# A change to a kernel

A Trainium2 kernel in Tile for eight cores. Each change is traced through the code before it is run; then its result is given, and at the end why.

## The inputs

From the reference program:

~~~python
D_MODEL = 1024
BATCH = 1
SEQ = 1024
DEPTH = 1
CHUNK = 64
MIX_WIDTH = D_MODEL
ATTN_WIDTH = MIX_WIDTH // 2
LRU_WIDTH = MIX_WIDTH - ATTN_WIDTH
ATTN_HEAD_DIM = 64
ATTN_HEADS = ATTN_WIDTH // (2 * ATTN_HEAD_DIM)
LRU_BLOCKS = 8
LRU_BLOCK_DIM = LRU_WIDTH // LRU_BLOCKS
CONV_WIDTH = 4
LRU_C = 8.0
Q_BLOCK = 128
IN_COLS = 3 * ATTN_WIDTH + 2 * LRU_WIDTH
PEER_HEADS = 8
PEER_N_KEYS = 128
PEER_N_EXPERTS = PEER_N_KEYS * PEER_N_KEYS
PEER_QUERY_DIM = 256
PEER_HALF = PEER_QUERY_DIM // 2
PEER_TOPK = 16
PEER_BLOCK = 128
EPS = 1e-6
kernel_name = "hybrid_diffattn_rglru_peer"
_drawn_inputs = setup_float32
def setup_float32(seed: int = 0) -> dict:
    key = jax.random.key(0)
    ks = jax.random.split(key, 24)
    f32 = jnp.float32
    L, D = DEPTH, D_MODEL
    nrm = lambda k, shape, s: jax.random.normal(k, shape, f32) * s
    a8 = jax.random.uniform(ks[14], (L, LRU_WIDTH), f32, 0.9, 0.999)
    a = a8 ** (1.0 / LRU_C)
    return {
        "x": jax.random.normal(ks[0], (BATCH, SEQ, D), f32),
        "norm1_g": 1.0 + nrm(ks[1], (L, D), 0.02),
        "w_in": nrm(ks[2], (L, D, IN_COLS), D ** -0.5),
        "lambda_q1": nrm(ks[3], (L, ATTN_HEAD_DIM), 0.1),
        "lambda_k1": nrm(ks[4], (L, ATTN_HEAD_DIM), 0.1),
        "lambda_q2": nrm(ks[5], (L, ATTN_HEAD_DIM), 0.1),
        "lambda_k2": nrm(ks[6], (L, ATTN_HEAD_DIM), 0.1),
        "subln_g": 1.0 + nrm(ks[7], (L, 2 * ATTN_HEAD_DIM), 0.02),
        "conv_w": nrm(ks[8], (L, CONV_WIDTH, LRU_WIDTH), CONV_WIDTH ** -0.5),
        "conv_b": nrm(ks[9], (L, LRU_WIDTH), 0.01),
        "w_rec_gate": nrm(ks[10], (L, LRU_BLOCKS, LRU_BLOCK_DIM, LRU_BLOCK_DIM), LRU_BLOCK_DIM ** -0.5),
        "b_rec_gate": nrm(ks[11], (L, LRU_WIDTH), 0.01),
        "w_in_gate": nrm(ks[12], (L, LRU_BLOCKS, LRU_BLOCK_DIM, LRU_BLOCK_DIM), LRU_BLOCK_DIM ** -0.5),
        "b_in_gate": nrm(ks[13], (L, LRU_WIDTH), 0.01),
        "lru_lambda": jnp.log(a) - jnp.log1p(-a),
        "w_out": nrm(ks[15], (L, MIX_WIDTH, D), MIX_WIDTH ** -0.5),
        "norm2_g": 1.0 + nrm(ks[16], (L, D), 0.02),
        "w_query": nrm(ks[17], (L, D, PEER_HEADS * PEER_QUERY_DIM), D ** -0.5),
        "sub_keys_1": nrm(ks[18], (L, PEER_N_KEYS, PEER_HALF), PEER_HALF ** -0.5),
        "sub_keys_2": nrm(ks[19], (L, PEER_N_KEYS, PEER_HALF), PEER_HALF ** -0.5),
        "expert_down": nrm(ks[20], (L, PEER_N_EXPERTS, D), D ** -0.5),
        "expert_up": nrm(ks[21], (L, PEER_N_EXPERTS, D), (PEER_HEADS * PEER_TOPK) ** -0.5),
        "norm_f_g": 1.0 + nrm(ks[22], (D,), 0.02),
    }
def setup_float32(seed=0):
    import zlib
    import numpy as np
    out = dict(_drawn_inputs(seed))
    spreads = {}
    factors = {'lambda_q1': 4.082,
     'lambda_k1': 3.011,
     'lambda_q2': 55.874,
     'subln_g': 5.137,
     'conv_b': 2.784,
     'b_rec_gate': 64.0,
     'b_in_gate': 64.0,
     'norm2_g': 8.0,
     'norm_f_g': 7.911}
    for name, (base, spread) in spreads.items():
        noise = np.random.default_rng([zlib.crc32(name.encode()), seed]).standard_normal(out[name].shape)
        drawn = base * np.exp(spread * noise) if base else spread * noise
        out[name] = __import__('jax').numpy.asarray(drawn.astype(out[name].dtype))
    for name, factor in factors.items():
        out[name] = (out[name] * factor).astype(out[name].dtype)
    return out
def setup_inputs():
    return {k: jnp.asarray(v).astype(jnp.bfloat16) for k, v in setup_float32(0).items()}
~~~

## The kernel

This version passes the check below. Parts that the changes do not touch are left out, as marked.

~~~python
import numpy as np
import concourse.bass as bass
import concourse.tile as tile
from concourse import masks, mybir
AF = mybir.ActivationFunctionType
ALU = mybir.AluOpType
AX = mybir.AxisListType
BF = mybir.dt.bfloat16
F32 = mybir.dt.float32
I32 = mybir.dt.int32
GROUPS = [list(range(8))]
EPS = 1e-6
LAMBDA_INIT = 0.8 - 0.6
LOWEST = -3.4028234663852886e38
STAIR = [(0, 1, 16), (1, 1, 8), (2, 1, 5), (3, 1, 4), (4, 1, 3), (5, 3, 2), (8, 8, 1)]
NCAND = 50
def input_shard_spec():
    ax = ("core_a", "core_b", "hbm")
    return {
        "x": (None, ax, None),
        "w_rec_gate": (None, ax, None, None),
        "w_in_gate": (None, ax, None, None),
# ... lines 23 to 30 left out
def kernel(tc, ins, outs, dbg=None):
    nc = tc.nc
    dbg = dbg or {}
    PE, DVE, ACT, POOL, SP = nc.tensor, nc.vector, nc.scalar, nc.gpsimd, nc.sync
    pid = nc.vector.partition_id()
    ins = {k: v[tuple(slice(None) for _ in v.shape)] for k, v in ins.items()}
# ... lines 37 to 46 left out
    ):
        def T(shape, dt, name, tag=None, pool=P):
            return pool.tile(shape, dt, name=name, tag=tag or name)
        def Z(zone, kb, shape, dt, name):
            return zone.tile(shape, dt, name=name, offset=kb * 1024)
        def bank(shape, dt, b, name):
            return PS.tile(shape, dt, name=name, offset=b * 2048)
        SYNC = mybir.DependencyInfo(mybir.DependencyClass.Sync, mybir.DependencyReason.DATA)
        NOSYNC = mybir.DependencyInfo(mybir.DependencyClass.NoSync, mybir.DependencyReason.DATA)
        chain = []
        def bulk(out, in_, window=3):
            d = SP.dma_start(out=out, in_=in_)
            if len(chain) >= window:
                tc.add_manual_dep(d.ins, chain[-window].ins.name, SYNC, reason="bounded backlog of bulk loads")
            chain.append(d)
# ... lines 62 to 68 left out
        w_lru = T([128, 8, 1024], BF, "w_lru", "R16a")
        w_qkv = T([128, 8, 1536], BF, "w_qkv", "R32a")
        wj = w_in.rearrange("(j p) c -> p j c", p=128)
        for j in range(8):
            bulk(w_qkv[:, j, 0:1024], wj[:, j, 0:1024], window=5)
        for j in range(8):
            bulk(w_lru[:, j, :], wj[:, j, 1536:2560], window=4)
        for j in range(0, 8, 2):
            bulk(w_qkv[:, j:j + 2, 1024:1536], wj[:, j:j + 2, 1024:1536])
        idb = T([128, 128], BF, "idb")
        masks.make_identity(nc, idb[:])
        POOL.dma_start(out=vec2[0:4, 0:64], in_=ins["conv_w"][0])
        POOL.dma_start(out=vec2[4:5, 0:64], in_=ins["conv_b"])
        POOL.dma_start(out=vec2[5:6, 0:64], in_=ins["b_rec_gate"])
        POOL.dma_start(out=vec2[6:7, 0:64], in_=ins["b_in_gate"])
        POOL.dma_start(out=vec2[7:8, 0:64], in_=ins["lru_lambda"])
        wz = Z(Z1, 8, [128, 512], BF, "wz")
        DVE.memset(wz[:], 0.0)
# ... lines 87 to 89 left out
        DVE.memset(blkX[:], 0.0)
        for hf in range(2):
            cs = slice(64 * hf, 64 * hf + 64)
            POOL.dma_start(out=blkA[cs, cs], in_=ins["w_rec_gate"][0, 0])
            POOL.dma_start(out=blkX[cs, cs], in_=ins["w_in_gate"][0, 0])
        mtab = T([2, 2, 4, 64], BF, "mtab")
        POOL.memset(mtab[:], 0.0)
        POOL.affine_select(out=mtab[:], in_=mtab[:], pattern=[[2, 2], [-1, 4], [0, 64]], base=0, channel_multiplier=1, compare_op=ALU.is_ge, fill=-1e30)
        for n, k in enumerate(("lambda_q1", "lambda_k1", "lambda_q2", "lambda_k2")):
            POOL.dma_start(out=vec2[8 + n:9 + n, 0:64], in_=ins[k])
        POOL.dma_start(out=vec[16:17, :], in_=ins["subln_g"])
        POOL.dma_start(out=vec[8:16, :], in_=ins["norm2_g"].rearrange("o (j p) -> (o j) p", p=128))
        gf8 = T([8, 128], BF, "gf8")
        POOL.dma_start(out=gf8[:], in_=ins["norm_f_g"].rearrange("(c e) -> c e", e=128))
        sk = T([128, 2, 128], BF, "sk")
        POOL.dma_start(out=sk[:, 0, :], in_=ins["sub_keys_1"][0])
        POOL.dma_start(out=sk[:, 1, :], in_=ins["sub_keys_2"][0])
        qoh = T([2, 128], BF, "qoh")
        POOL.memset(qoh[:], 1.0)
        POOL.affine_select(out=qoh[:], in_=qoh[:], pattern=[[1, 128]], base=0, channel_multiplier=-64, compare_op=ALU.is_ge, fill=0.0)
        POOL.affine_select(out=qoh[:], in_=qoh[:], pattern=[[-1, 128]], base=63, channel_multiplier=64, compare_op=ALU.is_ge, fill=0.0)
        io32 = T([128, 128], I32, "io32")
        POOL.iota(io32[:], pattern=[[1, 128]], base=0, channel_multiplier=0)
        iob = T([128, 128, 16], BF, "iob")
        POOL.iota(iob[:], pattern=[[1, 128], [0, 16]], base=0, channel_multiplier=0, allow_small_or_imprecise_dtypes=True)
        w_out = Z(Z2, 0, [128, 8, 1024], BF, "w_out")
        wq = T([128, 8, 2048], BF, "wq", "R32a")
        downT = T([128, 8, 2048], BF, "downT")
        dr = [T([128, 2, 1024], BF, f"dr{i}", "qa" if i % 2 == 0 else "qb", pool=Q)[:] for i in range(4)]
        drB = T([128, 8, 1024], BF, "drB", "R16a")
        dr += [drB[:, 2 * i:2 * i + 2, :] for i in range(4)]
        for i in range(8):
            for k in range(2):
                bulk(dr[i][:, k, :], ins["expert_down"][0][256 * i + 128 * k:256 * i + 128 * k + 128, :])
        for j in (4, 5, 6, 7, 0, 1, 2, 3):
            bulk(w_out[:, j, :], ins["w_out"][0][128 * j:128 * j + 128, :])
        for n in range(2):
            for j in range(8):
                bulk(wq[:, j, 1024 * n:1024 * n + 1024], ins["w_query"][0][128 * j:128 * j + 128, 1024 * n:1024 * n + 1024])
        dts = {}
        def dt_pe(i):
            dts[i] = bank([128, 8, 128], BF, (0, 1, 3, 4)[i % 4], f"dt{i}")
            for j in range(8):
                PE.transpose(dts[i][:, j, :], dr[i // 2][:, i % 2, 128 * j:128 * j + 128], idb[:])
        def dt_ev(i):
            if i % 2:
                ACT.activation(downT[:, :, 128 * i:128 * i + 128], dts[i][:], AF.Copy)
            else:
                DVE.tensor_copy(downT[:, :, 128 * i:128 * i + 128], dts[i][:])
        def dt_tile(i):
            dt_pe(i)
            dt_ev(i)
        def rsqrt(out_, in_, scale, bias, tmp):
            ln = ACT.activation(tmp, in_, AF.Ln, scale=scale, bias=bias)
            ACT.activation(out_, tmp, AF.Exp, scale=-0.5)
            return ln
# ... lines 146 to 150 left out
        DVE.memset(lnhalf[:], float(np.log(0.5)))
        def a2a(*pairs):
            with tc.collective(replica_groups=GROUPS, shared_outs=[d_ for d_, _ in pairs], sems=1) as cc:
                (r,) = cc.sems
                inc = 0
                for d_, s_ in pairs:
                    inc += cc.remote_dma_broadcast_einops(d_, s_, remote_sem=r, rearrange="R p S f -> S p R f")
                cc.wait_inc(r, inc, acquire=[d_ for d_, _ in pairs])
# ... lines 159 to 162 left out
        xsq = Z(Z1, 26, [128, 1024], BF, "xsq")
        wps = bank([128, 512], F32, 7, "wps")
        def warm(n):
            for _ in range(n):
                PE.matmul(wps[:], lhsT=wz[:, 0:128], rhs=wz[:], start=True, stop=True)
        warm(4)
        vps = bank([128, 512], BF, 6, "vps")
        PE.transpose(vps[:, 0:8], vec[0:8, :], idb[0:8, 0:8])
        warm(7)
        vT = T([128, 17], F32, "vT")
        ACT.activation(xsq[:, 0:512], x_own[:, 0:512], AF.Square, accum_out=st1[:, 0:1])
        DVE.scalar_tensor_tensor(out=xsq[:, 512:1024], in0=x_own[:, 512:1024], scalar=1.0, in1=x_own[:, 512:1024], op0=ALU.mult, op1=ALU.mult, accum_out=st1[:, 1:2])
        DVE.tensor_tensor(out=st1[:, 2:3], in0=st1[:, 0:1], in1=st1[:, 1:2], op=ALU.add)
# ... lines 176 to 179 left out
        PJ = [bank([128, 4, 128], F32, b, f"PJ{b}") for b in range(4)]
        VP = bank([128, 512], F32, 6, "VP")
        xtp = bank([128, 8, 128], BF, 5, "xtp")
        xT = Z(Z1, 2, [128, 8, 128], BF, "xT")
        for hf in range(2):
            js = slice(4 * hf, 4 * hf + 4)
            for j in range(4 * hf, 4 * hf + 4):
                PE.transpose(xtp[:, j, :], xs[:, 128 * j:128 * j + 128], idb[:])
            warm(2)
            DVE.tensor_tensor(out=xT[:, js, :], in0=xtp[:, js, :], in1=vT[:, js].unsqueeze(2).to_broadcast([128, 4, 128]), op=ALU.mult)
        def proj(w, b0, j):
            for m in range(8):
                PE.matmul(PJ[b0 + m // 4][:, m % 4, :], lhsT=w[:, j, 128 * m:128 * m + 128], rhs=xT[:, j, :], start=j == 0 and m % 4 == 0, stop=j == 7 and m % 4 == 3)
# ... lines 193 to 198 left out
        vs_ = Z(Z1, 12, [128, 4, 2, 128], BF, "vs_")
# ... lines 200 to 204 left out
        vr = Z(Z1, 18, [128, 8, 128], BF, "vr")
# ... lines 206 to 223 left out
        DVE.tensor_tensor(out=ab[:, 1:2], in0=ab[:, 0:1], in1=lv, op=ALU.max)
        lp = T([128, 2], F32, "lp")
        DVE.tensor_tensor(out=lp[:], in0=vL[:, 8:12:2], in1=vL[:, 9:12:2], op=ALU.mult)
# ... lines 227 to 235 left out
        oT = {0: oa[:, 0], 1: oa[:, 1], 3: oa[:, 3], 2: ob2[:]}
        def at_s(t):
            nk = 256 * (t + 1)
            for m in range(2):
                S[t, m] = bank([128, nk], F32, sbank[t][m], f"S{t}{m}")[:]
                ms = slice(64 * m, 64 * m + 64)
                for c0 in range(0, nk, 512):
                    c1 = min(nk, c0 + 512)
                    PE.matmul(S[t, m][:, c0:c1], lhsT=qsel[ms, t, :], rhs=kr[ms].rearrange("p r f -> p (r f)")[:, c0:c1], start=True, stop=c1 < nk)
                PE.matmul(S[t, m][:, nk - 256:nk], lhsT=qoh[:], rhs=mrow[:], start=False, stop=True)
        def at_m(t):
            for m in range(2):
                DVE.tensor_reduce(out=nm[:, m, t:t + 1], in_=S[t, m], axis=AX.X, op=ALU.max, negate=True)
        def at_e(t, m):
            nk = 256 * (t + 1)
            pb[t, m] = T([128, 1024], BF, "pb%d" % m, ("qc", "qd")[m], pool=Q)
            ACT.activation(pb[t, m][:, 0:nk], S[t, m], AF.Exp, bias=nm[:, m, t:t + 1], accum_out=nm[:, 2 + m, t:t + 1])
        def at_c(t):
            nk = 256 * (t + 1)
            DVE.reciprocal(nm[:, 4, t:t + 1], nm[:, 3, t:t + 1])
            DVE.scalar_tensor_tensor(out=nm[:, 5, t:t + 1], in0=nm[:, 2, t:t + 1], scalar=nlam[:], in1=nm[:, 4, t:t + 1], op0=ALU.mult, op1=ALU.mult)
            pc[t] = T([128, 1024], BF, "pc", "fr", pool=Q)
            DVE.scalar_tensor_tensor(out=pc[t][:, 0:nk], in0=pb[t, 1][:, 0:nk], scalar=nm[:, 5, t:t + 1], in1=pb[t, 0][:, 0:nk], op0=ALU.mult, op1=ALU.add)
        def at_t(t):
            nk = 256 * (t + 1)
            pt = bank([128, 1024], BF, 1 if t == 3 else 6, f"pt{t}")
            for k in range(2 * t + 2):
                PE.transpose(pt[:, 128 * k:128 * k + 128], pc[t][:, 128 * k:128 * k + 128], idb[:])
            pcT[t] = Z1.tile([128, nk], BF, name=f"pcT{t}", offset=pcoff[t])
            if t == 3:
                ACT.activation(pcT[t][:, 0:nk], pt[:, 0:nk], AF.Copy)
            else:
                DVE.tensor_copy(pcT[t][:, 0:nk], pt[:, 0:nk])
        def at_q(t):
            on = T([128, 128], BF, "on", pool=Q)
            ACT.activation(on[:], oT[t], AF.Square, accum_out=nm[:, 6, t:t + 1])
        def at_v(t, sq=True):
            for k in range(2 * t + 2):
                PE.matmul(oT[t], lhsT=pcT[t][:, 128 * k:128 * k + 128], rhs=vr[:, k, :], start=k == 0, stop=k == 2 * t + 1)
            if sq:
                at_q(t)
        ACT.activation(ab[:, 2:3], ab[:, 1:2], AF.Exp, scale=-1.0)
        ACT.activation(ab[:, 3:4], ab[:, 2:3], AF.Ln, bias=1.0)
        for j in range(2, 5):
            proj(w_lru, 0, j)
        lps = bank([128, 2], F32, 7, "lps")
        PE.matmul(lps[:], lhsT=onesf[:], rhs=lp[:], start=True, stop=True)
        le = T([128, 2], F32, "le")
        ACT.activation(le[:], lps[:], AF.Exp, scale=0.5)
        c4 = T([128, 1], F32, "c4")
        c4n = T([128, 1], F32, "c4n")
        DVE.scalar_tensor_tensor(out=c4n[:], in0=ab[:, 0:1], scalar=0.0, in1=ab[:, 3:4], op0=ALU.max, op1=ALU.add)
# ... lines 288 to 290 left out
        DVE.scalar_tensor_tensor(out=nlam[:], in0=le[:, 1:2], scalar=-LAMBDA_INIT, in1=le[:, 0:1], op0=ALU.add, op1=ALU.subtract)
        skp = bank([128, 2, 128], BF, 7, "skp")
        for k in range(2):
            PE.transpose(skp[:, k, :], sk[:, k, :], idb[:])
        skT = T([128, 2, 128], BF, "skT")
        DVE.tensor_copy(skT[:], skp[:])
        ACT.preload_act_table_set("exp_and_others")
        for j in range(5, 8):
            if j == 6:
                wps2 = bank([128, 512], F32, 7, 'wps2')
                for _ in range(5):
                    PE.matmul(wps2[:], lhsT=idb[:], rhs=xT[:, 0:4, :], start=True, stop=True)
            proj(w_lru, 0, j)
        DVE.tensor_copy(qsel[:], qr[:].rearrange("p (t z) f -> p t z f", z=2)[:, :, bass.ds(par, 1), :].rearrange("p t z f -> p (t z) f"))
# ... lines 305 to 310 left out
        for z in range(2):
            DVE.tensor_copy(lsx[:, z::2, :], PJ[0][64 * z:64 * z + 64])
            ACT.activation(lsg[:, z::2, :], PJ[1][64 * z:64 * z + 64], AF.Copy)
        lrg = Z(Z1, 29, [64, 8, 128], BF, "lrg")
        a2a((lrx[:, 4:1028].rearrange("p (r f) -> p r f", r=8), lsx[:]), (lrg[:], lsg[:]))
        at_m(1)
        at_e(1, 0)
        at_e(1, 1)
        at_m(3)
        at_e(3, 0)
        at_e(3, 1)
        for j in range(8):
            PE.matmul(VP[:], lhsT=xT[:, j, :], rhs=w_qkv[:, j, 1024:1536], start=j == 0, stop=j == 7)
        ACT.activation(vs_[:], VP[:].rearrange("p (a f) -> p a f", f=128).unsqueeze(2).to_broadcast([128, 4, 2, 128]), AF.Copy)
        a2a((vr[:], vs_[:].rearrange("p a z f -> p (a z) f")))
        at_c(1)
        at_c(3)
        yps = bank([128, 512], F32, 1, "yps")
        gps_ = bank([128, 512], F32, 0, "gps_")
        for hf in range(2):
            ps_ = slice(64 * hf, 64 * hf + 64)
            for t in range(4):
                PE.matmul(yps[ps_, :], lhsT=cw[:, t, :], rhs=lrx[:, 512 * hf + 1 + t:512 * hf + 513 + t], start=t == 0, stop=t == 3)
        for hf in range(2):
            ps_ = slice(64 * hf, 64 * hf + 64)
            PE.matmul(gps_[ps_, :], lhsT=idb[0:64, 0:64], rhs=lrg[:, 4 * hf:4 * hf + 4, :], start=True, stop=True)
        y = Z(Z1, 31, [128, 512], BF, "y")
        DVE.tensor_scalar_add(y[:], yps[:], vL[:, 4:5])
        gt = Z(Z2, 30, [128, 512], F32, "gt")
        ACT.activation(gt[:], gps_[:], AF.Copy)
        at_s(2)
        za = bank([128, 512], F32, 0, "za")
        zi = bank([128, 512], F32, 1, "zi")
        PE.matmul(za[:], lhsT=blkA[:], rhs=y[:], start=True, stop=True)
        PE.matmul(zi[:], lhsT=blkX[:], rhs=y[:], start=True, stop=True)
        at_m(2)
        tr = Z(Z2, 16, [128, 512], F32, "tr")
        ti = Z(Z2, 18, [128, 512], F32, "ti")
        av = Z(Z2, 20, [128, 512], F32, "av")
        tt = Z(Z2, 22, [128, 512], F32, "tt")
        a2 = Z(Z2, 24, [128, 512], F32, "a2")
        gq = Z(Z2, 26, [128, 512], F32, "gq")
        ACT.activation(tr[:], za[:], AF.Tanh, scale=0.5, bias=hb[:, 0:1])
        ACT.activation(ti[:], zi[:], AF.Tanh, scale=0.5, bias=hb[:, 1:2])
        ACT.activation(av[:], tr[:], AF.Exp, scale=c4[:], bias=c4[:])
        ACT.activation(tt[:], tr[:], AF.Tanh, scale=c4n[:], bias=c4n[:])
        at_s(0)
        at_m(0)
        at_t(1)
        at_t(3)
        POOL.tensor_tensor(out=gq[:], in0=gt[:], in1=gt[:], op=ALU.mult)
        POOL.tensor_scalar(gq[:], gq[:], 0.044715, 1.0, op0=ALU.mult, op1=ALU.add)
        POOL.tensor_tensor(out=gq[:], in0=gq[:], in1=gt[:], op=ALU.mult)
        DVE.tensor_tensor(out=a2[:], in0=av[:], in1=av[:], op=ALU.mult)
        DVE.scalar_tensor_tensor(out=tt[:], in0=a2[:], scalar=1.0, in1=tt[:], op0=ALU.add, op1=ALU.mult)
        DVE.tensor_scalar_max(tt[:], tt[:], 1e-12)
# ... lines 367 to 375 left out
        POOL.tensor_tensor(out=gq[:], in0=gq[:], in1=gt[:], op=ALU.mult)
        at_c(0)
        at_t(0)
        dt_pe(0)
        at_c(2)
        at_t(2)
        ACT.activation(tt[:], tt[:], AF.Ln)
        ACT.activation(tt[:], tt[:], AF.Exp, scale=0.5, bias=lnhalf[:])
        at_v(0, False)
        at_v(2, False)
        dt_pe(1)
        at_q(1)
        at_q(3)
        at_q(0)
        at_q(2)
        dt_ev(0)
        DVE.scalar_tensor_tensor(out=ti[:], in0=ti[:], scalar=1.0, in1=y[:], op0=ALU.add, op1=ALU.mult)
        DVE.tensor_tensor(out=nm[:, 0], in0=nm[:, 2], in1=nm[:, 2], op=ALU.mult)
        DVE.tensor_scalar(nm[:, 0], nm[:, 0], EPS, None, op0=ALU.mult)
        dt_pe(2)
        DVE.tensor_tensor(out=ti[:], in0=ti[:], in1=tt[:], op=ALU.mult)
        dt_pe(3)
        hh = Z(Z2, 28, [128, 512], F32, "hh")
        h0 = T([128, 1], F32, "h0")
        lsend = Z(Z1, 20, [64, 8, 128], BF, "lsend")
        def l_out(n):
            ps_ = slice(64 * n, 64 * n + 64)
            eng = DVE if n else POOL
            eng.tensor_tensor(out=lsend[:, 4 * n:4 * n + 4, :].rearrange("p a b -> p (a b)"), in0=hh[ps_, :], in1=gq[ps_, :], op=ALU.mult)
        DVE.scalar_tensor_tensor(out=nm[:, 1], in0=nm[:, 6], scalar=1.0 / 128, in1=nm[:, 0], op0=ALU.mult, op1=ALU.add)
# ... lines 406 to 411 left out
        DVE.tensor_tensor(out=on2[:, 0:2], in0=oa[:, 0:2], in1=nm[:, 1, 0:2].unsqueeze(2).to_broadcast([128, 2, 128]), op=ALU.mult)
# ... lines 413 to 428 left out
        orecv = Z(Z1, 4, [128, 8, 128], BF, "orecv")
        a2a((orecv[:], osend[:].rearrange("p t z f -> p (t z) f")), (lrecv[:], lsend[:]))
        dt_ev(3)
        dt_ev(2)
        for i in range(4, 8):
            dt_tile(i)
        mixL = Z(Z1, 6, [128, 4, 128], BF, "mixL")
        mixA = Z(Z1, 7, [128, 4, 128], BF, "mixA")
        DVE.tensor_copy(mixA[:], orecv[:].rearrange("p (t z) f -> p t z f", z=2)[:, :, bass.ds(par, 1), :].rearrange("p t z f -> p (t z) f"))
        DVE.tensor_copy(mixL[0:64], lrecv[:, 0::2, :])
        DVE.tensor_copy(mixL[64:128], lrecv[:, 1::2, :])
        h = T([128, 1024], F32, "h", "t4")
        sh = T([128, 4], F32, "sh")
        hps = [bank([128, 512], F32, (2, 7)[n], f"hp{n}") for n in range(2)]
        for n in range(2):
            cs = slice(512 * n, 512 * n + 512)
# ... lines 445 to 450 left out
        for i in range(8, 11):
            dt_pe(i)
        for n in range(2):
            cs = slice(512 * n, 512 * n + 512)
            DVE.tensor_tensor(out=h[:, cs], in0=hps[n][:], in1=x_own[:, cs], op=ALU.add)
            hsq = T([128, 512], BF, "hsq", "qd", pool=Q)
            ACT.activation(hsq[:], h[:, cs], AF.Square, accum_out=sh[:, n:n + 1])
        dt_ev(8)
        dt_pe(11)
        DVE.tensor_tensor(out=sh[:, 2:3], in0=sh[:, 0:1], in1=sh[:, 1:2], op=ALU.add)
        rsqrt(sh[:, 3:4], sh[:, 2:3], 1.0 / 1024, epsc[:], sh[:, 2:3])
        dt_ev(9)
        dt_ev(10)
        hn = Z(Z1, 12, [128, 1024], BF, "hn")
        hnT = {j: bank([128, n, 128], BF, bk, f"hnT{j}") for j, n, bk in ((0, 4, 5), (4, 2, 6), (6, 2, 7))}
        xno = T([128, 8, 128], BF, "xno")
        for n in (1, 0):
            DVE.tensor_scalar_mul(hn[:, 512 * n:512 * n + 512], h[:, 512 * n:512 * n + 512], sh[:, 3:4])
        for j0, nj in ((6, 2), (4, 2), (0, 4)):
            for j in range(nj):
                PE.transpose(hnT[j0][:, j, :], hn[:, 128 * (j0 + j):128 * (j0 + j) + 128], idb[:])
        for j in range(6, 8):
            ACT.activation(xno[:, j], hnT[6][:, j - 6], AF.Copy, scale=vT[:, 8 + j:9 + j])
        for j0, nj in ((4, 2), (0, 4)):
            DVE.tensor_tensor(out=xno[:, j0:j0 + nj], in0=hnT[j0][:], in1=vT[:, 8 + j0:8 + j0 + nj].unsqueeze(2).to_broadcast([128, nj, 128]), op=ALU.mult)
        dt_pe(12)
        dt_pe(13)
        dt_ev(11)
        dt_ev(12)
        dt_pe(14)
        dt_ev(13)
        dt_pe(15)
        dt_ev(14)
        dt_ev(15)
        xnT = T([128, 8, 8, 128], BF, "xnT", "R16a")
        with tc.collective(replica_groups=GROUPS, shared_outs=[xnT[:]], sems=1) as cc:
            (r,) = cc.sems
            inc = cc.remote_dma_broadcast_einops(
                xnT[:].rearrange("p r j t -> p r (j t)"), xno[:].rearrange("p j t -> p (j t)"), remote_sem=r, repeat="R p f -> S p R f")
            cc.wait_inc(r, inc, acquire=[xnT[:]])
        hdram = nc.dram_tensor("hdram", [128, 1024], F32)
        SP.dma_start(out=hdram[:, :], in_=h[:])
        hT = T([128, 8, 128], F32, "hT")
        for c in range(8):
            SP.dma_start(out=hT[16 * c:16 * c + 16, :, :], in_=hdram[:, 128 * c:128 * c + 128].rearrange("(u i) e -> i u e", i=16))
        qs = T([128, 16, 128], BF, "qs", "t4")
        sI = Z(Z1, 24, [128, 16, 128], F32, "sI")
        V = T([128, 16, 16], F32, "V")
        def top_keys(l0, l1):
            for l in range(l0, l1):
                DVE.max(out=V[:, l, 0:8], in_=sI[:, l, :])
                DVE.match_replace(out=sI[:, l, :], in_to_replace=V[:, l, 0:8], in_values=sI[:, l, :], imm_value=LOWEST)
                DVE.max(out=V[:, l, 8:16], in_=sI[:, l, :])
        def key_scores(g):
            sps = bank([128, 4, 128], F32, 4 + g, f"sps{g}")
            for k in range(4):
                l = 4 * g + k
                PE.matmul(sps[:, k, :], lhsT=qs[:, l, :], rhs=skT[:, l % 2, :], start=True, stop=True)
            DVE.scalar_tensor_tensor(
                out=sI[:, 4 * g:4 * g + 4, :].bitcast(I32), in0=sps[:].bitcast(I32), scalar=-128,
                in1=io32[:].unsqueeze(1).to_broadcast([128, 4, 128]), op0=ALU.bitwise_and, op1=ALU.bitwise_or)
        for g in range(4):
            qp = bank([128, 4, 128], F32, 4 + g, f"qp{g}")
            for k in range(4):
                for j in range(8):
                    ct = 4 * g + k
                    PE.matmul(qp[:, k, :], lhsT=wq[:, j, 128 * ct:128 * ct + 128], rhs=xno[:, j, :], start=j == 0, stop=j == 7)
            ACT.activation(qs[:, 4 * g:4 * g + 4, :], qp[:], AF.Copy)
            if g:
                key_scores(g - 1)
                if g < 3:
                    top_keys(4 * (g - 1), 4 * g)
        key_scores(3)
        manual.__exit__(None, None, None)
        top_keys(8, 16)
        W = Z(Z2, 0, [128, 16, 8, 8, 16], BF, "W")
        hand = tc.manual_schedule(engines={mybir.EngineType.PE, mybir.EngineType.Activation})
        hand.__enter__()
        todo = [(hf, i) for hf in range(2) for i in range(16)]
        def down(n):
            for hf, i in todo[:n]:
                a = bank([128, 4, 8, 16], F32, 2 + (16 * hf + i) % 6, f"a{hf}{i}")
                for j in range(8):
                    PE.matmul(a[:], lhsT=downT[:, j, 128 * i:128 * i + 128], rhs=xnT[:, :, j, 64 * hf:64 * hf + 64].rearrange("p r (u t) -> p u r t", t=16), start=j == 0, stop=j == 7)
                ACT.activation(W[:, i, 4 * hf:4 * hf + 4], a[:], AF.Gelu_apprx_tanh)
            del todo[:n]
        down(7)
        up = T([128, 16, 1024], BF, "up", "R32a")
        for j in range(16):
            SP.dma_start(out=up[:, j, :], in_=ins["expert_up"][0][128 * j:128 * j + 128, :])
        sel = Z1.tile([128, 8, NCAND], F32, name="sel", offset=16384 + 6400)
        POOL.memset(sel[:], LOWEST)
        gp = Z1.tile([128, 8, NCAND], I32, name="gp", offset=8192)
# ... lines 544 to 546 left out
        cand = Z1.tile([128, 8, NCAND], F32, name="cand", offset=16384)
        ctmp = Z1.tile([128, 8, NCAND], F32, name="ctmp", offset=17984)
        pay = Z1.tile([128, 8, NCAND], I32, name="pay", offset=19584)
# ... lines 550 to 555 left out
        DVE.scalar_tensor_tensor(out=c1[:], in0=c1[:], scalar=0x40000000, in1=c1h[:], op0=ALU.bitwise_or, op1=ALU.bitwise_or)
        DVE.tensor_scalar(c2[:], V2i, 127, 16, op0=ALU.bitwise_and, op1=ALU.logical_shift_left)
        def stair(dst, a_, b_, op):
            off = 0
            for a0, na, nb in STAIR:
                d = dst[:, :, off:off + na * nb].rearrange("p h (a b) -> p h a b", b=nb)
                i0 = a_[:, :, a0:a0 + na].unsqueeze(3).to_broadcast([128, 8, na, nb])
                i1 = b_[:, :, 0:nb].unsqueeze(2).to_broadcast([128, 8, na, nb])
                if na == 1:
                    d, i0, i1 = d[:, :, 0, :], i0[:, :, 0, :], i1[:, :, 0, :]
                if nb == 1:
                    d, i0, i1 = d[:, :, :, 0], i0[:, :, :, 0], i1[:, :, :, 0]
                DVE.tensor_tensor(out=d, in0=i0, in1=i1, op=op)
                off += na * nb
        stair(cand[:], V1, V2, ALU.add)
        stair(pay[:], c1[:], c2[:], ALU.bitwise_or)
        SC = T([128, 8, 16], F32, "SC")
# ... lines 573 to 577 left out
        mxb = SC[:, :, 0:1]
        DVE.tensor_tensor(out=e16[:], in0=SC[:], in1=mxb.to_broadcast([128, 8, 16]), op=ALU.subtract)
        ACT.activation(e16[:], e16[:], AF.Exp)
        rz = T([128, 8], F32, "rz")
        DVE.tensor_reduce(out=rz[:], in_=e16[:], axis=AX.X, op=ALU.add)
        DVE.reciprocal(rz[:], rz[:])
        DVE.tensor_tensor(out=ctmp[:], in0=cand[:], in1=mxb.to_broadcast([128, 8, NCAND]), op=ALU.subtract)
        ACT.activation(ctmp[:], ctmp[:], AF.Exp)
        DVE.tensor_tensor(
            out=gp[:].bitcast(BF)[:, :, 0::2], in0=ctmp[:], in1=rz[:].unsqueeze(2).to_broadcast([128, 8, NCAND]), op=ALU.mult)
        DVE.tensor_tensor(out=pay[:], in0=pay[:], in1=gp[:], op=ALU.bitwise_or)
        msk = Z1.tile([128, 8, NCAND], I32, name="msk", offset=21184)
        DVE.tensor_tensor(out=msk[:], in0=cand[:], in1=SC[:, :, 15:16].to_broadcast([128, 8, NCAND]), op=ALU.is_ge)
        DVE.copy_predicated(sel[:].bitcast(I32), msk[:], pay[:])
        PAY = T([128, 8, 16], F32, "PAY")
# ... lines 593 to 596 left out
        PI = PAY[:].rearrange("p a b -> p (a b)").bitcast(I32)
        dec = T([128, 3, 128], I32, "dec")
        DVE.tensor_scalar(dec[:, 0, :], PI, 24, 63, op0=ALU.logical_shift_right, op1=ALU.bitwise_and)
        DVE.tensor_scalar(dec[:, 2, :], PI, 25, 64, op0=ALU.logical_shift_right, op1=ALU.bitwise_and)
        DVE.tensor_tensor(out=dec[:, 0, :], in0=dec[:, 0, :], in1=dec[:, 2, :], op=ALU.bitwise_or)
        DVE.tensor_scalar(dec[:, 1, :], PI, 16, 127, op0=ALU.logical_shift_right, op1=ALU.bitwise_and)
        decb = T([128, 3, 128], BF, "decb")
        DVE.tensor_copy(decb[:, 0:2, :], dec[:, 0:2, :])
        DVE.tensor_copy(decb[:, 2, :], PAY[:].rearrange("p a b -> p (a b)").bitcast(BF)[:, 0::2])
        down(5)
        dps = bank([128, 3, 128], BF, 0, "dps")
        for k in range(3):
            PE.transpose(dps[:, k, :], decb[:, k, :], idb[:])
        IT = T([128, 3, 128], BF, "IT")
        DVE.tensor_copy(IT[:], dps[:])
        down(2)
        Gr = []
        for q in range(4):
            Gs = Z(Z1, 8 * (q % 2), [128, 8, 16, 32], BF, f"Gs{q}")
            for s in range(2):
                t0 = 32 * q + 16 * s
                E1 = T([128, 128, 16], BF, "E1", "qa", pool=Q)
                E2 = T([128, 128, 16], BF, "E2", "qb", pool=Q)
                def bc(k):
                    return IT[:, k, t0:t0 + 16].unsqueeze(1).to_broadcast([128, 128, 16])
                DVE.tensor_tensor(out=E1[:], in0=iob[:], in1=bc(0), op=ALU.is_equal)
                DVE.tensor_tensor(out=E1[:], in0=E1[:], in1=bc(2), op=ALU.mult)
                DVE.tensor_tensor(out=E2[:], in0=iob[:], in1=bc(1), op=ALU.is_equal)
                for g in range(4):
                    if g == 2:
                        down(1)
                    gps = bank([128, 4, 128], F32, g % 2, f"gps{q}{s}{g}")
                    for t in range(4):
                        PE.matmul(gps[:, t, :], lhsT=E2[:, :, 4 * g + t], rhs=E1[:, :, 4 * g + t], start=True, stop=True)
                    to = 16 * s + 4 * g
                    ACT.activation(
                        Gs[:, :, :, to:to + 4].rearrange("p r i t -> p t r i"), gps[:].rearrange("p t (r i) -> p t r i", r=8), AF.Copy)
                down(1)
            gr = Z(Z1, 16 + 8 * (q % 2), [128, 8, 16, 32], BF, f"Gr_{q}")
            Gr.append(gr)
            with tc.collective(replica_groups=GROUPS, shared_outs=[gr[:]], sems=1) as cc:
                (r,) = cc.sems
                inc = cc.remote_dma_broadcast_einops(
                    gr[:].rearrange("p r i t -> p r (i t)"), Gs[:].rearrange("p r i t -> p r (i t)"), remote_sem=r, rearrange="R p S f -> S p R f")
                cc.wait_inc(r, inc, acquire=[gr[:]])
        down(len(todo))
        rts = {}
        def gate(q, i0, i1):
            for i in range(i0, i1):
                wv = W[:, i, 2 * q:2 * q + 2]
                DVE.tensor_tensor(out=wv, in0=wv, in1=Gr[q][:, :, i, :].rearrange("p r (u t) -> p u r t", t=16), op=ALU.mult)
        def finish(u):
            yy = T([128, 128], F32, "yy", pool=Q)
            DVE.tensor_tensor(out=yy[:], in0=rts[u][:], in1=hT[:, u, :], op=ALU.add)
            ysq = T([128, 128], F32, "ysq", pool=Q)
            st = T([128, 4], F32, "st", pool=Q)
            ACT.activation(ysq[:], yy[:], AF.Square, accum_out=st[:, 0:1])
            sps_ = bank([128, 1], F32, 0, f"fs{u}")
            PE.matmul(sps_[:], lhsT=blk[:], rhs=st[:, 0:1], start=True, stop=True)
            rsqrt(st[:, 2:3], sps_[:], 1.0 / 1024, epsc[:], st[:, 1:2])
            fo = T([128, 128], BF, "fo", pool=Q)
            DVE.scalar_tensor_tensor(out=fo[:], in0=yy[:], scalar=st[:, 2:3], in1=gfT[:], op0=ALU.mult, op1=ALU.mult)
            fr = T([128, 8, 128], BF, "fr", pool=Q)
            with tc.collective(replica_groups=GROUPS, shared_outs=[fr[:]], sems=1) as cc:
                (r,) = cc.sems
                inc = cc.remote_dma_broadcast_einops(fr[:], fo[:], remote_sem=r, repeat="R (c i) e -> S (R i) c e", sizes={"i": 16})
                cc.wait_inc(r, inc, acquire=[fr[:]])
            SP.dma_start(out=out.rearrange("(r u i) f -> u r i f", u=8, i=16)[u], in_=fr[:].rearrange("p c e -> p (c e)"))
        hand.__exit__(None, None, None)
        tc.keep_in_program_order(ACT.preload_act_table_set("natural_log_exp_and_others"))
        with tc.manual_schedule(engines={mybir.EngineType.PE, mybir.EngineType.Activation, mybir.EngineType.DVE}):
            for q in range(3):
                gate(q, 0, 16)
            rep = T([16, 8, 16], BF, "rep")
            DVE.tensor_copy(rep[:], idb[0:16, 0:16].unsqueeze(1).to_broadcast([16, 8, 16]))
            bps = bank([128, 128], F32, 0, "bps")
            PE.matmul(bps[:], lhsT=rep[:].rearrange("p a b -> p (a b)"), rhs=rep[:].rearrange("p a b -> p (a b)"), start=True, stop=True)
            blk = T([128, 128], F32, "blk")
            DVE.tensor_copy(blk[:], bps[:])
            rep2 = T([8, 8, 16], BF, "rep2")
            DVE.tensor_copy(rep2[:], idb[0:8, 0:8].unsqueeze(2).to_broadcast([8, 8, 16]))
            gfp = bank([128, 128], F32, 1, "gfp")
            PE.matmul(gfp[:], lhsT=rep2[:].rearrange("p a b -> p (a b)"), rhs=gf8[:], start=True, stop=True)
            gfT = T([128, 128], F32, "gfT")
            DVE.tensor_copy(gfT[:], gfp[:])
            for u in range(8):
                ob = T([128, 1024], BF, "ob", "qc", pool=Q)
                for n in range(2):
                    op_ = bank([128, 512], F32, 4 + 2 * (u % 2) + n, f"op{u}{n}")
                    cs = slice(512 * n, 512 * n + 512)
                    for i in range(16):
                        PE.matmul(op_[:], lhsT=W[:, i, u].rearrange("p r t -> p (r t)"), rhs=up[:, i, cs], start=i == 0, stop=i == 15)
                        if u and n == 1 and i == 4:
                            finish(u - 1)
                    if n:
                        ACT.activation(ob[:, cs], op_[:], AF.Copy)
                    else:
                        DVE.tensor_copy(ob[:, cs], op_[:])
                        if u < 2:
                            gate(3, 8 * u, 8 * u + 8)
                rt = T([128, 128], BF, "rt", pool=Q)
                with tc.collective(replica_groups=GROUPS, shared_ins=[ob[:]], shared_outs=[rt[:]], sems=1) as cc:
                    (r,) = cc.sems
                    inc = cc.remote_dma_broadcast_einops(
                        rt[:], ob[:], remote_sem=r, reduce="R (S i) (c e) -> S (c i) e", sizes={"i": 16, "c": 8}, op=ALU.add)
                    cc.wait_inc(r, inc, acquire=[ob[:]])
                rts[u] = rt
            finish(7)
        for name, ap in dbg.items():
            SP.dma_start(out=ap, in_=locals()[name][:])
~~~

## The check

Each version is built for the chip and then run in the instruction-level simulator with its race detector on. The run must end, and the outputs must be finite and agree with the reference within bounds. A version can fail by a data race, a semaphore race, a deadlock, NaN or inf, wrong values, a read of memory that it has not written, or a refusal by the build. The simulator fills memory that was never written with NaN and refuses most reads of bytes that still belong to an earlier tile. Tile gives a tile its slot at its first write; tiles of one tag take their slots in the order in which the code first writes them, while other ready work may be reordered; a deadlock over slots is found when the kernel is built.

## Change 1, to the kernel above

~~~diff
--- before.py
+++ after.py
@@ -116,9 +116,9 @@
         wq = T([128, 8, 2048], BF, "wq", "R32a")
         downT = T([128, 8, 2048], BF, "downT")
         dr = [T([128, 2, 1024], BF, f"dr{i}", "qa" if i % 2 == 0 else "qb", pool=Q)[:] for i in range(4)]
-        drB = T([128, 8, 1024], BF, "drB", "R16a")
-        dr += [drB[:, 2 * i:2 * i + 2, :] for i in range(4)]
-        for i in range(8):
+        drB = T([128, 4, 1024], BF, "drB", "R16a")
+        dr += [drB[:, 2 * i:2 * i + 2, :] for i in range(2)]
+        for i in range(6):
             for k in range(2):
                 bulk(dr[i][:, k, :], ins["expert_down"][0][256 * i + 128 * k:256 * i + 128 * k + 128, :])
         for j in (4, 5, 6, 7, 0, 1, 2, 3):
@@ -128,11 +128,11 @@
                 bulk(wq[:, j, 1024 * n:1024 * n + 1024], ins["w_query"][0][128 * j:128 * j + 128, 1024 * n:1024 * n + 1024])
         dts = {}
         def dt_pe(i):
-            dts[i] = bank([128, 8, 128], BF, (0, 1, 3, 4)[i % 4], f"dt{i}")
+            dts[i] = bank([128, 8, 128], BF, (0, 1, 3, 4)[i % 4] if i < 12 else i % 2, f"dt{i}")
             for j in range(8):
                 PE.transpose(dts[i][:, j, :], dr[i // 2][:, i % 2, 128 * j:128 * j + 128], idb[:])
         def dt_ev(i):
-            if i % 2:
+            if i % 2 or i > 11:
                 ACT.activation(downT[:, :, 128 * i:128 * i + 128], dts[i][:], AF.Copy)
             else:
                 DVE.tensor_copy(downT[:, :, 128 * i:128 * i + 128], dts[i][:])
@@ -319,12 +319,7 @@
         at_m(3)
         at_e(3, 0)
         at_e(3, 1)
-        for j in range(8):
-            PE.matmul(VP[:], lhsT=xT[:, j, :], rhs=w_qkv[:, j, 1024:1536], start=j == 0, stop=j == 7)
-        ACT.activation(vs_[:], VP[:].rearrange("p (a f) -> p a f", f=128).unsqueeze(2).to_broadcast([128, 4, 2, 128]), AF.Copy)
-        a2a((vr[:], vs_[:].rearrange("p a z f -> p (a z) f")))
         at_c(1)
-        at_c(3)
         yps = bank([128, 512], F32, 1, "yps")
         gps_ = bank([128, 512], F32, 0, "gps_")
         for hf in range(2):
@@ -343,6 +338,9 @@
         zi = bank([128, 512], F32, 1, "zi")
         PE.matmul(za[:], lhsT=blkA[:], rhs=y[:], start=True, stop=True)
         PE.matmul(zi[:], lhsT=blkX[:], rhs=y[:], start=True, stop=True)
+        for j in range(8):
+            PE.matmul(VP[:], lhsT=xT[:, j, :], rhs=w_qkv[:, j, 1024:1536], start=j == 0, stop=j == 7)
+        at_c(3)
         at_m(2)
         tr = Z(Z2, 16, [128, 512], F32, "tr")
         ti = Z(Z2, 18, [128, 512], F32, "ti")
@@ -354,6 +352,8 @@
         ACT.activation(ti[:], zi[:], AF.Tanh, scale=0.5, bias=hb[:, 1:2])
         ACT.activation(av[:], tr[:], AF.Exp, scale=c4[:], bias=c4[:])
         ACT.activation(tt[:], tr[:], AF.Tanh, scale=c4n[:], bias=c4n[:])
+        ACT.activation(vs_[:], VP[:].rearrange("p (a f) -> p a f", f=128).unsqueeze(2).to_broadcast([128, 4, 2, 128]), AF.Copy)
+        a2a((vr[:], vs_[:].rearrange("p a z f -> p (a z) f")))
         at_s(0)
         at_m(0)
         at_t(1)
@@ -473,27 +473,14 @@
             ACT.activation(xno[:, j], hnT[6][:, j - 6], AF.Copy, scale=vT[:, 8 + j:9 + j])
         for j0, nj in ((4, 2), (0, 4)):
             DVE.tensor_tensor(out=xno[:, j0:j0 + nj], in0=hnT[j0][:], in1=vT[:, 8 + j0:8 + j0 + nj].unsqueeze(2).to_broadcast([128, nj, 128]), op=ALU.mult)
-        dt_pe(12)
-        dt_pe(13)
         dt_ev(11)
-        dt_ev(12)
-        dt_pe(14)
-        dt_ev(13)
-        dt_pe(15)
-        dt_ev(14)
-        dt_ev(15)
         xnT = T([128, 8, 8, 128], BF, "xnT", "R16a")
         with tc.collective(replica_groups=GROUPS, shared_outs=[xnT[:]], sems=1) as cc:
             (r,) = cc.sems
             inc = cc.remote_dma_broadcast_einops(
                 xnT[:].rearrange("p r j t -> p r (j t)"), xno[:].rearrange("p j t -> p (j t)"), remote_sem=r, repeat="R p f -> S p R f")
             cc.wait_inc(r, inc, acquire=[xnT[:]])
-        hdram = nc.dram_tensor("hdram", [128, 1024], F32)
-        SP.dma_start(out=hdram[:, :], in_=h[:])
-        hT = T([128, 8, 128], F32, "hT")
-        for c in range(8):
-            SP.dma_start(out=hT[16 * c:16 * c + 16, :, :], in_=hdram[:, 128 * c:128 * c + 128].rearrange("(u i) e -> i u e", i=16))
-        qs = T([128, 16, 128], BF, "qs", "t4")
+        qs = Z(Z1, 16, [128, 16, 128], BF, "qs")
         sI = Z(Z1, 24, [128, 16, 128], F32, "sI")
         V = T([128, 16, 16], F32, "V")
         def top_keys(l0, l1):
@@ -502,7 +489,7 @@
                 DVE.match_replace(out=sI[:, l, :], in_to_replace=V[:, l, 0:8], in_values=sI[:, l, :], imm_value=LOWEST)
                 DVE.max(out=V[:, l, 8:16], in_=sI[:, l, :])
         def key_scores(g):
-            sps = bank([128, 4, 128], F32, 4 + g, f"sps{g}")
+            sps = bank([128, 4, 128], F32, (5, 6, 7, 2)[g], f"sps{g}")
             for k in range(4):
                 l = 4 * g + k
                 PE.matmul(sps[:, k, :], lhsT=qs[:, l, :], rhs=skT[:, l % 2, :], start=True, stop=True)
@@ -510,17 +497,30 @@
                 out=sI[:, 4 * g:4 * g + 4, :].bitcast(I32), in0=sps[:].bitcast(I32), scalar=-128,
                 in1=io32[:].unsqueeze(1).to_broadcast([128, 4, 128]), op0=ALU.bitwise_and, op1=ALU.bitwise_or)
         for g in range(4):
-            qp = bank([128, 4, 128], F32, 4 + g, f"qp{g}")
+            qp = bank([128, 4, 128], F32, (5, 6, 7, 2)[g], f"qp{g}")
             for k in range(4):
                 for j in range(8):
                     ct = 4 * g + k
                     PE.matmul(qp[:, k, :], lhsT=wq[:, j, 128 * ct:128 * ct + 128], rhs=xno[:, j, :], start=j == 0, stop=j == 7)
-            ACT.activation(qs[:, 4 * g:4 * g + 4, :], qp[:], AF.Copy)
+            ev = ACT.activation(qs[:, 4 * g:4 * g + 4, :], qp[:], AF.Copy)
+            if g == 0:
+                first_query = ev
             if g:
                 key_scores(g - 1)
                 if g < 3:
                     top_keys(4 * (g - 1), 4 * g)
         key_scores(3)
+        def after(d):
+            tc.add_manual_dep(d.ins, first_query.ins.name, SYNC, reason="the gather of normalized tokens goes first")
+        hdram = nc.dram_tensor("hdram", [128, 1024], F32)
+        after(SP.dma_start(out=hdram[:, :], in_=h[:]))
+        hT = T([128, 8, 128], F32, "hT")
+        for c in range(8):
+            SP.dma_start(out=hT[16 * c:16 * c + 16, :, :], in_=hdram[:, 128 * c:128 * c + 128].rearrange("(u i) e -> i u e", i=16))
+        for i in (6, 7):
+            dr.append(T([128, 2, 1024], BF, f"dr{i}", "qa" if i % 2 == 0 else "qb", pool=Q)[:])
+            for k in range(2):
+                after(SP.dma_start(out=dr[i][:, k, :], in_=ins["expert_down"][0][256 * i + 128 * k:256 * i + 128 * k + 128, :]))
         manual.__exit__(None, None, None)
         top_keys(8, 16)
         W = Z(Z2, 0, [128, 16, 8, 8, 16], BF, "W")
@@ -529,7 +529,7 @@
         todo = [(hf, i) for hf in range(2) for i in range(16)]
         def down(n):
             for hf, i in todo[:n]:
-                a = bank([128, 4, 8, 16], F32, 2 + (16 * hf + i) % 6, f"a{hf}{i}")
+                a = bank([128, 4, 8, 16], F32, 2 + (16 * hf + i + 1) % 6, f"a{hf}{i}")
                 for j in range(8):
                     PE.matmul(a[:], lhsT=downT[:, j, 128 * i:128 * i + 128], rhs=xnT[:, :, j, 64 * hf:64 * hf + 64].rearrange("p r (u t) -> p u r t", t=16), start=j == 0, stop=j == 7)
                 ACT.activation(W[:, i, 4 * hf:4 * hf + 4], a[:], AF.Gelu_apprx_tanh)
@@ -603,7 +603,13 @@
         decb = T([128, 3, 128], BF, "decb")
         DVE.tensor_copy(decb[:, 0:2, :], dec[:, 0:2, :])
         DVE.tensor_copy(decb[:, 2, :], PAY[:].rearrange("p a b -> p (a b)").bitcast(BF)[:, 0::2])
-        down(5)
+        down(2)
+        dt_tile(12)
+        dt_tile(13)
+        down(2)
+        dt_tile(14)
+        dt_tile(15)
+        down(1)
         dps = bank([128, 3, 128], BF, 0, "dps")
         for k in range(3):
             PE.transpose(dps[:, k, :], decb[:, k, :], idb[:])
@@ -667,18 +673,6 @@
         with tc.manual_schedule(engines={mybir.EngineType.PE, mybir.EngineType.Activation, mybir.EngineType.DVE}):
             for q in range(3):
                 gate(q, 0, 16)
-            rep = T([16, 8, 16], BF, "rep")
-            DVE.tensor_copy(rep[:], idb[0:16, 0:16].unsqueeze(1).to_broadcast([16, 8, 16]))
-            bps = bank([128, 128], F32, 0, "bps")
-            PE.matmul(bps[:], lhsT=rep[:].rearrange("p a b -> p (a b)"), rhs=rep[:].rearrange("p a b -> p (a b)"), start=True, stop=True)
-            blk = T([128, 128], F32, "blk")
-            DVE.tensor_copy(blk[:], bps[:])
-            rep2 = T([8, 8, 16], BF, "rep2")
-            DVE.tensor_copy(rep2[:], idb[0:8, 0:8].unsqueeze(2).to_broadcast([8, 8, 16]))
-            gfp = bank([128, 128], F32, 1, "gfp")
-            PE.matmul(gfp[:], lhsT=rep2[:].rearrange("p a b -> p (a b)"), rhs=gf8[:], start=True, stop=True)
-            gfT = T([128, 128], F32, "gfT")
-            DVE.tensor_copy(gfT[:], gfp[:])
             for u in range(8):
                 ob = T([128, 1024], BF, "ob", "qc", pool=Q)
                 for n in range(2):
@@ -686,14 +680,27 @@
                     cs = slice(512 * n, 512 * n + 512)
                     for i in range(16):
                         PE.matmul(op_[:], lhsT=W[:, i, u].rearrange("p r t -> p (r t)"), rhs=up[:, i, cs], start=i == 0, stop=i == 15)
-                        if u and n == 1 and i == 4:
+                        if u and n == 1 and i == 9:
                             finish(u - 1)
                     if n:
                         ACT.activation(ob[:, cs], op_[:], AF.Copy)
                     else:
                         DVE.tensor_copy(ob[:, cs], op_[:])
-                        if u < 2:
-                            gate(3, 8 * u, 8 * u + 8)
+                        if u == 0:
+                            rep = T([16, 8, 16], BF, "rep")
+                            DVE.tensor_copy(rep[:], idb[0:16, 0:16].unsqueeze(1).to_broadcast([16, 8, 16]))
+                            bps = bank([128, 128], F32, 0, "bps")
+                            PE.matmul(bps[:], lhsT=rep[:].rearrange("p a b -> p (a b)"), rhs=rep[:].rearrange("p a b -> p (a b)"), start=True, stop=True)
+                            blk = T([128, 128], F32, "blk")
+                            DVE.tensor_copy(blk[:], bps[:])
+                            rep2 = T([8, 8, 16], BF, "rep2")
+                            DVE.tensor_copy(rep2[:], idb[0:8, 0:8].unsqueeze(2).to_broadcast([8, 8, 16]))
+                            gfp = bank([128, 128], F32, 1, "gfp")
+                            PE.matmul(gfp[:], lhsT=rep2[:].rearrange("p a b -> p (a b)"), rhs=gf8[:], start=True, stop=True)
+                            gfT = T([128, 128], F32, "gfT")
+                            DVE.tensor_copy(gfT[:], gfp[:])
+                        if u < 4:
+                            gate(3, 4 * u, 4 * u + 4)
                 rt = T([128, 128], BF, "rt", pool=Q)
                 with tc.collective(replica_groups=GROUPS, shared_ins=[ob[:]], shared_outs=[rt[:]], sems=1) as cc:
                     (r,) = cc.sems
~~~

### Trace

1. The diff, in order.
   - drB shrinks to [128,4,1024]; dr covers indices 0..5; the expert_down bulk loop runs 6 trips.
   - dt banks for i≥12 become i%2, and i>11 evacuates on ACT.
   - The VP matmuls, vs_, the vr exchange and at_c(3) move later.
   - dt 12..15 leave the norm section; the hdram/hT block moves.
   - qs goes from tag t4 to Z1 at 16 KiB.
   - sps/qp banks become (5,6,7,2).
   - `after` and the loads of dr6, dr7 (tags qa, qb) are new.
   - down banks shift by one; dt_tile(12..15) go between down calls.
   - rep/blk/gfT move into u==0; finish moves to i==9; gate(3) takes four i per u.

2. drB and its indices. `dr[i // 2]` for i=8..11 reads dr[4], dr[5], which are drB[:,0:2] and drB[:,2:4]; the loop writes both for i=4,5. No dt below 12 touches dr[6]. The slot R16a stays sized by w_lru and xnT (16 KiB), so drB's 8 KiB fits. xnT takes the slot after the transposes of dt 11, which are traced before the collective.

3. dr6 and dr7. A tile is 2·1024·2 = 4096 B, as are dr0..3 and E1 (128·16·2). On qa the first writes go dr0, dr2, dr6, E1; on qb dr1, dr3, dr7, E2. The earlier tenants are last read by dt_pe(0..7), all before. E1 may need dr6's slot; dr6 is last read in dt_pe(13), before the Gs loop on the in-order PE list. The DMA waits `first_query.ins.name`, with the argument order of `bulk`: dependent first. first_query is bound at g==0, before `after` is used. The ACT op waits only on qp0. No cycle.

4. Is downT written before it is read? down(7) takes i=0..6; down(2) takes 7,8; dt 12,13; down(2) takes 9,10; dt 14,15; down(1) takes 11; the next down(2) takes 12,13. The first read of column 12 is traced after its ACT copy, so the dependency exists. The hf=1 calls come later still.

5. Banks of dt 12..15: 0,1,0,1. Earlier tenants dt8 and dt9 were evacuated by dt_ev(8), dt_ev(9). dt14 reuses bank 0 after ACT copies dt12; dps takes bank 0 after dt14's copy. PE order dt_pe(12), dt_pe(13), down, dt_pe(14) matches the ACT order, so neither engine waits on a later item of the other.

6. Banks of qp, sps and a. qp0 in 5 follows hnT0, qp1 in 6 follows hnT4, qp2 in 7 follows hnT6, qp3 in 2 follows hps[0]. sps0 follows the ACT copy of qp0, and so on; sps3 follows qp3 in 2. Down banks: i=0→3, 1→4, 2→5, 3→6, 4→7, 5→2, 6→3; the last (hf=1,i=15) is 2+32%6=4. Banks 3 and 4 held dt10 and dt11, evacuated by dt_ev(10), dt_ev(11). a5 in bank 2 waits for the DVE key op of sps3, which no down call feeds. PSUM's rule in the Trainium skill is that two engines must not meet in one bank and quadrant; each reuse here is a tile release, so ordered.

7. qs in Z1: 16·128·2 = 4096 B, bytes 16384..20480. vr (18..20 KiB) was last read in at_v, long before h. sI starts at 24 KiB. cand (16384), ctmp (17984) and pay (19584) overlap qs, yet their first writes follow top_keys, and qs is last read by key_scores(3) on PE, which waits on none of them. hn is at 12..14 KiB. Offsets of left-out tiles (pcT, lrecv, osend) are not seen, but all precede h in the dataflow.

8. h and hdram. h keeps tag t4 until the store; with qs gone from t4, no printed tile needs that slot before the store issues. hT loads carry no `after`, but they read hdram, written by the store just above them, so they follow it. hT is read only in finish.

9. VP moved behind at_s(2), za and zi. Could bank 6 belong to S2, whose release is at_e(2)? sbank is left out. at_e(2) is not printed before at_t(1), so it lies in the left-out lines after. In the passing code zi holds bank 1, za bank 0, and pt1 bank 6 is written on PE ahead of pt3, whose ACT copy precedes at_e(2) as written. If S2 or S0 held bank 6, that order would already stall under an in-order schedule. S2 needs two pairs, so banks 2..5 fit. For S1 and S3, at_e comes before VP in both versions. In the new order pt1 (bank 6) waits for vs_ on ACT; vs_ follows tr, ti, av, tt, which need za and zi, beside `hb`, `c4` and `c4n` written earlier. Closed, as far as the printed lines reach.

10. Longer lives. xT (Z1 2..4 KiB) and w_qkv last until VP. Newly written between the old and new places: y at Z1 31 KiB, gt in Z2, and pc only at at_c(3). None covers 2..4. wq (R32a) waits for w_qkv, and VP's operands were loaded before wq in the chain. vs_ at 12..14 and vr at 18..20 are written before pcT in the code, as pcT arises in at_t. at_v reads vr after the exchange in the code, since pcT precedes it.

11. at_c(3): the pc order remains 1,3,0,2, pb[3] was produced by at_e(3), and both pb pairs are released before the remaining at_e calls. On DVE it stands after y, which za needs, and before at_m(2); it waits only on ACT's at_e(3). No cycle.

12. Tail. At u=0 the PE list is op00 matmuls, bps (bank 0), gfp (bank 1), op01 matmuls; DVE is ob copy, rep, blk, rep2, gfT, gate. bps waits rep, rep waits the ob copy, and that waits op00 only. finish(0) first runs at u=1, i=9, after blk and gfT are bound and written; fs0 in bank 0 follows the blk copy. gate(3) covers i=0..4, 4..8, 8..12, 12..16 at u=0..3, writing W[:,i,6:8], first read at u=6. Other matmuls read different u slices.

13. New operands: ACT Copy reads bf16 PSUM into SBUF, which ACT may do; Copy sits in every table set, says the Trainium skill, so dt_ev among Gelu calls keeps the active set valid. SP DMAs touch HBM and SBUF only.

14. Weighing: no suspicion reached a failure. The riskiest new access is VP's write to bank 6 after at_s(2), closed by the passing placement of pt1 in bank 6 ahead of at_e(2); next is the dr6 load into a reused slot, closed by the release after the last transpose of its earlier tenant. What remains is the unseen sbank, pcoff and manual engine list. The forecast is a pass.

Verdict before the run: it passes the check (chance of passing: 85 in 100).

### Result

The version passed the check.

## Why change 1 passed

A near version deadlocked:

~~~text
concourse.bass_interp.DeadlockException: Deadlock detected!
Tile up_1190 (needed by I-1191, InstDMACopy from kernel.py::540) is waiting for a slot of tag 'R32a' of pool 'sb' (bufs=1); all of that tag's slots are held by wq_185.
Tile qs_889 (needed by I-925, InstActivation from kernel.py::505) is waiting for a slot of tag 't4' of pool 'sb' (bufs=1); all of that tag's slots are held by h_796.
If the tiles on a line above must be live at the same time, raise bufs= for their tag or give some of them another tag.
Core 0, ins I-959, InstActivation from kernel.py::505 deadlocked waiting for instruction I-925, InstActivation from kernel.py::505 to start in instruction I-959
[cut]
~~~

From that version to this one:

~~~diff
--- before.py
+++ after.py
@@ -481,5 +481,5 @@
                 xnT[:].rearrange("p r j t -> p r (j t)"), xno[:].rearrange("p j t -> p (j t)"), remote_sem=r, repeat="R p f -> S p R f")
             cc.wait_inc(r, inc, acquire=[xnT[:]])
-        qs = T([128, 16, 128], BF, "qs", "t4")
+        qs = Z(Z1, 16, [128, 16, 128], BF, "qs")
         sI = Z(Z1, 24, [128, 16, 128], F32, "sI")
         V = T([128, 16, 16], F32, "V")
~~~

The version could most easily have broken where it holds back the store of `h`. `after(SP.dma_start(out=hdram[:, :], in_=h[:]))` makes that store wait for `first_query`, the g == 0 copy into `qs`. `h` keeps its slot of tag `t4` until the store has read it.

In the near version `qs` also had tag `t4`. The g == 0 copy therefore waited for the slot of `h`, and the store that frees the slot waited for that copy. The message gives one half: `qs_889`, needed by I-925, waits for tag `t4` (bufs=1), held by `h_796`. The other half is the manual dependency in the code; the visible message does not name the store. `up_1190` waiting on `wq_185` is likely a consequence, since the matmuls that read `wq` are stuck behind the undrained copies.

`qs = Z(Z1, 16, [128, 16, 128], BF, "qs")` removes the tag. For its output the copy now needs only bytes 16384 to 20480 of Z1. The printed earlier tenant, `vr` at 18 to 20 KiB, is last read in `at_v`, which needs neither the store nor `first_query`.

In the kernel before change 1 `qs` shared `t4` safely: the store was issued without that dependency. The deciding rule, that a tile waits for its tag's slot, is in the message; the section on the check adds that a tile takes its slot at its first write.

On a chip. No chip run of this version is shown, and a pass in the simulator leaves that open.

The trace in hindsight. The forecast was right. Step 8 decided it: "with qs gone from t4, no printed tile needs that slot before the store issues". It did not spell out the cycle through `first_query` that the old tag would have closed, and step 14 ranked the bank 6 write as riskiest instead.

Step 3 is false in "The ACT op waits only on qp0": the copy also waits for Z1 bytes 16384 to 20480, which `vr` held in part. Its "No cycle" is true, but only through the placement that step 7 checks. Step 10 is false in "pc only at at_c(3)": `at_c(1)` stays at the old place and writes a `pc` tile before the moved VP matmuls, while `at_c(3)` comes after them. Both write pool Q under tag `fr`, so the conclusion that nothing covers 2 to 4 KiB of Z1 still stands.

Steps 7 and 9 leaned on left-out lines (`sbank`, `pcoff`, other Z1 tiles). The pass settles those doubts for the simulator. The banks, bytes and loop trips in the other steps recount correctly.

To carry over. When a change makes a tile's last read wait for a later instruction, check whether that instruction's output needs the slot that the tile still holds.
